# A change to a kernel

A Trainium2 kernel in raw Bass. Each change is traced through the code before it is run; then its result is given, and at the end why.

## The inputs

From the reference program:

~~~python
D_MODEL = 1024
BATCH = 1
SEQ = 256
DEPTH = 2
N_META = 16
BLOCK = 128
WINDOW = 128
RET_HEADS = 8
RET_QK_DIM = D_MODEL // 16
RET_V_DIM = D_MODEL // 8
ATT_Q_HEADS = 8
ATT_KV_HEADS = 2
ATT_GROUP = ATT_Q_HEADS // ATT_KV_HEADS
ATT_HEAD_DIM = D_MODEL // 16
ROPE_DIM = ATT_HEAD_DIM // 4
ROPE_THETA = 500000.0
XPOS_THETA = 10000.0
D_FF = 4 * D_MODEL
EPS = 1e-6
NEG_INF = -1e30
RET_QK = RET_HEADS * RET_QK_DIM
RET_V = RET_HEADS * RET_V_DIM
ATT_Q = ATT_Q_HEADS * ATT_HEAD_DIM
ATT_KV = ATT_KV_HEADS * ATT_HEAD_DIM
SPLITS = (RET_QK, RET_QK, RET_V, RET_V, ATT_Q, ATT_KV, ATT_KV, D_MODEL, D_MODEL)
D_IN = sum(SPLITS)
DEPTH_2 = 1
HEAD_DIM = 64
N_HEADS = D_MODEL // HEAD_DIM
N_HEADS_SB = N_HEADS // 2
N_HEADS_DIL = N_HEADS - N_HEADS_SB
D_SB = N_HEADS_SB * HEAD_DIM
D_DIL = N_HEADS_DIL * HEAD_DIM
DIL_PATTERNS = ((128, 1), (512, 4), (2048, 16))
N_BUCKETS = 32
MAX_DISTANCE = 2048
N_EXPERTS = 16
N_GROUPS = 4
EXPERTS_PER_GROUP = N_EXPERTS // N_GROUPS
def setup_inputs(seed=0):
    out = dict(first_inputs(seed))
    for name, value in second_inputs(seed + 1).items():
        if name != "x":
            out[name + "_2"] = value
    return out
def setup_inputs(seed=0):
    import zlib
    import numpy as np
    out = dict(_drawn_inputs(seed))
    spreads = {}
    factors = {'attn_sink': 8.0, 'g_sb_2': 4.657, 'g_dil_2': 4.711, 'ln2_b_2': 2.721, 'b_router_2': 6.099}
    for name, (base, spread) in spreads.items():
        noise = np.random.default_rng([zlib.crc32(name.encode()), seed]).standard_normal(out[name].shape)
        drawn = base * np.exp(spread * noise) if base else spread * noise
        out[name] = __import__('jax').numpy.asarray(drawn.astype(out[name].dtype))
    for name, factor in factors.items():
        out[name] = (out[name] * factor).astype(out[name].dtype)
    return out
~~~

## The kernel

This version passes the check below. Parts that the changes do not touch are left out, as marked.

~~~python
from contextlib import ExitStack
import concourse.bass as bass
from concourse import mybir
F32 = mybir.dt.float32
F32R = mybir.dt.float32r
ALU = mybir.AluOpType
ACT = mybir.ActivationFunctionType
AX = mybir.AxisListType
D = 1024
SEQ = 256
META = 16
TOK = SEQ + META
LAYERS = 2
KT = D // 128
PAIRS = 4
D_FF = 4 * D
FF_HALVES = 2
FF_BLOCKS = D_FF // 128 // FF_HALVES
EXPERTS = 16
TILES = [(0, 128), (128, 128), (256, TOK - 256)]
SPAN = 2 * TOK
ALPHA = 2.0 ** 0.25
RMS_EPS, HEAD_EPS, LN_EPS = 1e-6, 1e-6, 1e-5
NEG = -1e30
SLOTS = 4
G_GATE, G_SIG, G_RET, G_ATT = 0, 2, 6, 10
G_RETO, G_ATTO, G_MIX, G_FF = 12, 14, 15, 17
G_HALF = 8
G_LAYER = 33
G_QKV = LAYERS * G_LAYER
G_OUT = G_QKV + 6
G_EXP = G_OUT + 2
G_END = G_EXP + 6 * EXPERTS
GROUPS = G_END + 1
A_GATE, A_SIG, A_RET, A_ATT, A_RETO, A_ATTO, A_MIX, A_FF = 0, 4, 12, 20, 23, 27, 31, 35
A_HALF = 12
A_LAYER = 59
A_QKV = LAYERS * A_LAYER
A_OUT = A_QKV + 12
A_EXP = A_OUT + 4
C_GAIN, C_DECAY, C_SINK, C_LAYER = 0, 32, 48, 56
C_LN, C_GHEAD, C_BROUTER, C_SECOND = 0, 32, 40, 56
LN_SETS = 6
def load_exp_ln(nc, act):
    act.add_instruction(mybir.InstLoadActFuncSet(
        name=nc.get_next_instruction_name(), engine=mybir.EngineType.Activation,
        act_func_set_id=LN_SETS, ins=[], outs=[]))
def build_program(nc, weights, h_in, layer_par, second_par, rope, toeplitz, att_mask, squares,
                  stick, bias_map, bias_add, rel_bias, w_router, tie_order, lanes, ln_rows, out):
    with ExitStack() as ctx:
        def sb(name, shape, dt=F32):
            return ctx.enter_context(nc.sbuf_tensor(name, shape, dt))
        def sem(name):
            return ctx.enter_context(nc.semaphore(name))
# ... lines 55 to 58 left out
        wide = sb("wide", [128, KT, TOK])
        x_hi = sb("x_hi", [128, KT, TOK], F32R)
        x_lo = sb("x_lo", [128, KT, TOK], F32R)
        f_hi = sb("f_hi", [128, FF_BLOCKS, TOK], F32R)
        f_lo = sb("f_lo", [128, FF_BLOCKS, TOK], F32R)
        gates = sb("gates", [128, 3 * KT, TOK])
        q_att = sb("q_att", [128, PAIRS, TOK])
        raw_qk = sb("raw_qk", [128, 2, TOK])
        raw_v = sb("raw_v", [128, 2, TOK])
        q_rot = sb("q_rot", [128, TOK])
        k_rot = sb("k_rot", [128, TOK])
        v_tok = sb("v_tok", [128, 2, 3, 128])
# ... lines 71 to 74 left out
        head_bias = probs[:, 0:8 * 384].rearrange("p (h n) -> p h n", h=8)
        head_sq = sb("head_sq", [128, 2, TOK])
        head_rstd = sb("head_rstd", [128, 2, TOK])
        head_y = sb("head_y", [128, 2, TOK])
        row_sum = sb("row_sum", [128, TOK])
        rstd = sb("rstd", [128, TOK])
        small = sb("small", [128, 2, 4, 4])
# ... lines 82 to 85 left out
        par2 = sb("par2", [128, C_SECOND])
# ... lines 87 to 89 left out
        sq = sb("sq", [128, 10, 128])
        tri = sb("tri", [128, 2, 384])
        eps = sb("eps", [128, 2])
        def two_tiles(t):
            axes = "p a n -> p (a n)"
            return t[:, :, :].rearrange(axes)[:, 0:2 * 384].rearrange("p (j n) -> p j n", j=2)
        prob_flat = two_tiles(q_att)
        prob_tf = two_tiles(dist)
        log_rest = two_tiles(mask)
        start = gates[:, :, :].rearrange("p a n -> p (a n)")
        bmap, badd, brow = start[0:32, 0:512], start[0:8, 512:1024], start[0:8, 1024:1536]
        relb = sb("relb", [32, 8])
        wr = sb("wr", [128, KT, EXPERTS])
# ... lines 103 to 110 left out
        bias_dram = nc.dram_tensor("bias_dram", (8, 512), F32).ap()
        PERM_R, PERM_A, CENTER, IDENT, ONES_D, ONES_HEAD, ONES_HALF, AFTER, ALL_ONES, FLIP = range(10)
        banks = ctx.enter_context(nc.psum_tensor("banks", [128, 8, 512], F32))
        lin = [banks[:, i, :] for i in range(2)]
        ps = [banks[:, 2 + i, :] for i in range(6)]
        def flat(t):
            return t[:, :, :].rearrange("p a n -> p (a n)")
        ROW = D
        tok_hi, tok_lo = flat(f_hi)[:, 0:2 * ROW], flat(f_lo)[:, 0:2 * ROW]
        out_hi, out_lo = flat(f_hi)[:, 2 * ROW:3 * ROW], flat(f_lo)[:, 2 * ROW:3 * ROW]
        PAIR = 2 * 128
# ... lines 122 to 143 left out
        bias_s = sem("bias_s")
# ... lines 145 to 167 left out
        s_stage, s_vt, s_v, s_z = sem("s_stage"), sem("s_vt"), sem("s_v"), sem("s_z")
        s_abs, s_log, s_L, s_btw, s_arg, s_a, s_am = [sem("s_" + n) for n in ("abs", "log", "L", "btw", "arg", "a", "am")]
        s_o, s_sq, s_var, s_rs, s_y, s_hi, s_lo = [sem("s_" + n) for n in ("o", "sq", "var", "rs", "y", "hi", "lo")]
        d_S, d_max, d_exp, d_prob, d_pt, d_ptc = [sem("d_" + n) for n in ("S", "max", "exp", "prob", "pt", "ptc")]
# ... lines 172 to 197 left out
        N_CONST = 12
        TURNS, TAKES = (17, 19, 21, 22), (19, 21, 22, 23)
        block = ctx.enter_context(nc.Block())
        def at(t, i, n=TOK, p=slice(0, 128), c0=0):
            if type(i) is int:
                return t[p, i, c0:c0 + n]
            return t[p, bass.ds(i, 1), c0:c0 + n].rearrange("p a n -> p (a n)")
        def col(t, i):
            return t[:, bass.ds(i, 1)] if type(i) is not int else t[:, i:i + 1]
# ... lines 207 to 245 left out
        def _(pe):
# ... lines 247 to 261 left out
            def chunk(g, s, bank, a, rhs, kts, n, first=True, last=True, split_k=None):
                pe.wait_ge(split_ready, g * SLOTS + (s + 1 + SLOTS))
                if first:
                    pe.wait_ge(acc_free[bank], a + 1)
                chunk_mm(g, s, bank, rhs, kts, n, first, last, split_k=split_k)
            def group(g, a, rhs, n, split_k=None):
                for s in range(SLOTS):
                    chunk(g, s, s % 2, a + s // 2, rhs, range(KT), n, split_k=split_k if s == 0 else None)
            def pre_norm(l, which):
                for k in range(KT):
                    pe.wait_ge(norm_sq, (l * 2 + which) * KT + (k + 1))
                    mm = pe.matmul(ps[0][:, 0:TOK], sq[:, ONES_D, :], wide[:, k, :], start=k == 0, stop=k == KT - 1)
                mm.then_inc(norm_bc, 1)
            def post_norm(l, which):
                pe.wait_ge(norm_sum, l * 2 + (which + 1))
                pe.matmul(ps[0][:, 0:TOK], sq[:, ONES_D, :], row_sum[:, 0:TOK], start=True, stop=True)\
                    .then_inc(norm_bc, 1)
            X = (x_hi, x_lo)
            FF = (f_hi, f_lo)
# ... lines 281 to 283 left out
            with pe.Fori(0, LAYERS) as l:
                G = l * G_LAYER
                A = l * A_LAYER
# ... lines 287 to 340 left out
                def reto_chunk(i, s):
                    pe.wait_ge(y_lo, (l + 1) * 2 * PAIRS)
                    chunk(G + G_RETO + i, s, s % 2, A + A_RETO + i * 2 + s // 2, FF, range(KT), TOK)
# ... lines 344 to 393 left out
                post_norm(l, 1)
            with pe.Fori(0, 6) as i:
                group(i + G_QKV, i * 2 + A_QKV, X, SEQ, (x1_lo, 0))
            def stage_values(u):
                pe.wait_ge(s_stage, u + 1)
                for t in range(2):
                    mm = pe.matmul(ps[2][:, t * 128:(t + 1) * 128], raw_v[:, 0, t * 128:(t + 1) * 128],
                                   sq[:, IDENT, :], start=True, stop=True)
                mm.then_inc(s_vt, 1)
            def head_output(u, ready):
                pe.wait_ge(s_v, u + 1)
                for j in range(2):
                    p = slice(64 * j, 64 * j + 64)
                    pe.wait_ge(ready, ready_at(u, j))
                    pe.matmul(ps[4][p, 0:SEQ], v_tok[:, 0, 0, p], prob_tf[:, j, 0:SEQ], start=True, stop=False)
                    mm = pe.matmul(ps[4][p, 128:SEQ], v_tok[:, 0, 1, p], prob_tf[:, j, SEQ:384],
                                   start=False, stop=True)
                mm.then_inc(s_o, 1)
                pe.wait_ge(s_sq, u + 1)
                pe.matmul(ps[5][:, 0:SEQ], sq[:, ONES_HALF, :], head_sq[:, 0, 0:SEQ], start=True, stop=True)\
                    .then_inc(s_var, 1)
            with pe.Fori(0, PAIRS) as u:
                def ready_at(u, j):
                    return u * 2 + j + 1
                stage_values(u)
                for j in range(2):
                    p = slice(64 * j, 64 * j + 64)
                    pe.matmul(ps[j][:, 0:SEQ], raw_qk[p, 1, 0:128], raw_qk[p, 0, 0:SEQ], start=True, stop=True)
                    pe.matmul(ps[j][:, SEQ:384], raw_qk[p, 1, 128:SEQ], raw_qk[p, 0, 128:SEQ],
                              start=True, stop=True).then_inc(s_z, 1)
                for j in range(2):
                    pe.wait_ge(s_L, u * 2 + j + 1)
                    L = log_rest[:, j, :]
                    pe.matmul(ps[j][:, 0:SEQ], sq[:, AFTER, :], L[:, 0:SEQ], start=True, stop=False)
                    pe.matmul(ps[j][:, 128:SEQ], sq[:, ALL_ONES, :], L[:, SEQ:384], start=False, stop=True)
                    pe.matmul(ps[j][:, SEQ:384], sq[:, AFTER, :], L[:, SEQ:384], start=True, stop=True)\
                        .then_inc(s_btw, 1)
                head_output(u, s_am)
            pe.wait_ge(bias_s, 32)
            with pe.Fori(0, PAIRS) as n:
                def ready_at(u, j):
                    return (u - PAIRS) * 2 + j + 1
                u = n + PAIRS
                stage_values(u)
                for j in range(2):
                    p = slice(64 * j, 64 * j + 64)
                    pe.matmul(ps[j][:, 0:384], sq[:, FLIP, :], at(head_bias, n * 2 + j, 384),
                              start=True, stop=False)
                    pe.matmul(ps[j][:, 0:128], raw_qk[p, 0, 0:128], raw_qk[p, 1, 0:128],
                              start=False, stop=False)
                    pe.matmul(ps[j][:, 128:384], raw_qk[p, 0, 128:SEQ], raw_qk[p, 1, 0:SEQ],
                              start=False, stop=True).then_inc(d_S, 1)
                for j in range(2):
                    pe.wait_ge(d_prob, n * 2 + j + 1)
                    P = prob_flat[:, j, :]
                    pe.transpose(ps[j][:, 0:128], P[:, 0:128], sq[:, IDENT, :])
                    pe.transpose(ps[j][:, 128:256], P[:, 128:256], sq[:, IDENT, :])
                    pe.transpose(ps[j][:, 256:384], P[:, 256:384], sq[:, IDENT, :]).then_inc(d_pt, 1)
                head_output(u, d_ptc)
            pe.wait_ge(s_lo, 2 * PAIRS)
            with pe.Fori(0, 2) as i:
                group(i + G_OUT, i * 2 + A_OUT, X, SEQ)
            def layer_norm(k):
                pe.wait_ge(ln_s1, k + 1)
                pe.matmul(ps[0][:, 0:SEQ], sq[:, ONES_D, :], row_sum[:, 0:SEQ], start=True, stop=True)\
                    .then_inc(ln_mean, 1)
                pe.wait_ge(ln_s2, k + 1)
                pe.matmul(ps[1][:, 0:SEQ], sq[:, ONES_D, :], row_sum[:, 0:SEQ], start=True, stop=True)\
                    .then_inc(ln_var, 1)
# ... lines 463 to 498 left out
            def gather(j):
                src = (tok_hi, tok_lo)[j // 2]
                for i in range(KT // 2):
                    k = i + KT // 2 * (j % 2)
                    for t in range(2):
                        mm = pe.matmul(two_banks[0][:, i * PAIR:(i + 1) * PAIR],
                                       src[:, t * ROW + k * 128:t * ROW + (k + 1) * 128], sel[t],
                                       start=t == 0, stop=t == 1)
                mm.then_inc(gathered, 1)
            def scatter():
                for t in range(2):
                    for src in (out_lo, out_hi):
                        for b in range(2):
                            mm = pe.matmul(banks[:, 4 + 2 * t + b, :], sel_t[t],
                                           src[:, b * 512:(b + 1) * 512], start=False, stop=False,
                                           skip_group_check=True)
                mm.then_inc(scattered, 1)
            def experts(p):
# ... lines 517 to 522 left out
                with pe.Fori(0, EXPERTS // 2) as pair:
                    for q in range(2):
                        E = pair * 2 + (q + EXPERTS * p)
                        def rows(n, hi, lo, x0, dst):
                            s, k = n % SLOTS, n % KT
                            pe.wait_ge(split_ready,
                                       (pair * 12 + (base + 6 * q + n // SLOTS)) * SLOTS + (s + 1 + SLOTS))
                            wh, wl = [w[:, s, :, :].rearrange("p k m -> p (k m)") for w in (w_hi, w_lo)]
                            steps = [(lo, wh), (hi, wl), (hi, wh)]
                            for i, (x, w) in enumerate(steps):
                                for b in range(2):
                                    mm = pe.matmul(banks[:, 2 * dst + b, :], x[:, k, x0:x0 + 128],
                                                   w[:, b * 512:(b + 1) * 512],
                                                   start=k == 0 and i == 0, stop=k == KT - 1 and i == 2)
                            mm.then_inc(chunk_done, 1)
# ... lines 538 to 586 left out
        def _(act):
            A_ = nc.scalar.activation
            def split(g, s):
                act.wait_ge(landed[s], (g + 1) * 16)
                act.wait_ge(chunk_done, g * SLOTS + (s + 1))
                A_(w_hi[:, s, :, :], raw[:, s, :, :], ACT.Copy).then_inc(hi_ready, 1)
            def ahead(g, s):
                split(g + (s + 2) // SLOTS, (s + 2) % SLOTS)
            def product(g, s):
                act.wait_ge(chunk_done, g * SLOTS + (s + 1 + SLOTS))
            def power_half(dst, src, scale, bias):
                A_(dst, src, ACT.Ln, scale=scale, bias=bias)
                act.drain()
                return A_(dst, dst, ACT.Exp, scale=-0.5)
            def evac(g, s, dst, func=ACT.Copy, scale=1.0):
                product(g, s)
                return A_(dst, lin[s % 2][:, 0:TOK], func, scale=scale)
            def squares(w):
                for k in range(KT):
                    act.wait_ge(h_ready, w * KT + (k + 1))
                    A_(wide[:, k, :], h[:, k, :], ACT.Square).then_inc(norm_sq, 1)
# ... lines 608 to 610 left out
            with act.Fori(0, LAYERS) as l:
                G = l * G_LAYER
# ... lines 613 to 657 left out
                for s in range(SLOTS):
# ... lines 659 to 665 left out
                    else:
                        A_(q_att[:, s - 2, :], lin[s % 2][:, 0:TOK], ACT.Copy).then_inc(acc_free[s % 2], 1)
                for s in range(SLOTS):
                    g = G + G_ATT + 1
                    ahead(g, s)
                    if s < 2:
                        product(g, s)
                        A_(q_att[:, s + 2, :], lin[s % 2][:, 0:TOK], ACT.Copy).then_inc(acc_free[s % 2], 1)
                act.wait_ge(a_vt, l + 1)
                A_(v_tok[:, 0, 0:2, :], ps[2][:, 0:256].rearrange("p (t n) -> p t n", t=2), ACT.Copy)
                A_(v_tok[0:16, 0, 2, :], ps[2][0:16, 256:384], ACT.Copy).then_inc(a_v, 1)
                act.drain()
                with act.Fori(0, PAIRS // 2) as i:
                    for q in range(2):
                        u = l * PAIRS + i * 2 + q
                        A_(raw_qk[:, 0, :], at(q_att, i * 2 + q), ACT.Copy).then_inc(a_stage, 1)
                        for j in range(2):
                            act.wait_ge(a_max, u * 2 + j + 1)
# ... lines 684 to 702 left out
                for s in range(SLOTS):
                    ahead(G + G_ATTO, s)
                    for k in (2 * s, 2 * s + 1):
                        act.wait_ge(m_ready, l * KT + k + 1)
                        A_(x_hi[:, k, :], wide[:, k, :], ACT.Copy).then_inc(m_hi, 1)
                with act.Fori(0, 2) as i:
                    for s in range(SLOTS):
                        ahead(G + G_MIX + i, s)
                        if s == 0:
                            act.wait_ge(m_lo, (l + 1) * KT)
                        evac(G + G_MIX + i, s, at(wide, i * 4 + s)).then_inc(acc_free[s % 2], 1)
                        act.drain().then_inc(mix_ready, 1)
                act.wait_ge(norm_bc, l * 4 + 2)
                power_half(rstd[:, :], ps[0][:, 0:TOK], 1.0, eps[:, 0:1]).then_inc(norm_rstd, 1)
                squares(l * 2 + 1)
                act.wait_ge(norm_bc, l * 4 + 3)
                power_half(rstd[:, :], ps[0][:, 0:TOK], 1.0, eps[:, 0:1]).then_inc(norm_rstd, 1)
                for k in range(KT):
                    act.wait_ge(u_ready, (l * 2 + 1) * KT + k + 1)
                    A_(x_hi[:, k, :], wide[:, k, :], ACT.Copy).then_inc(u_hi, 1)
                with act.Fori(0, FF_HALVES) as f:
                    with act.Fori(0, 4) as i:
                        for s in range(SLOTS):
                            ahead(G + G_FF + f * G_HALF + i, s)
                            act.wait_ge(f_act, (l * FF_HALVES + f) * FF_BLOCKS + i * 4 + (s + 1))
                            A_(at(f_hi, i * 4 + s), head_y[:, s % 2, :], ACT.Copy).then_inc(f_hi_s, 1)
                    with act.Fori(0, 4) as i:
                        for s in range(SLOTS):
                            ahead(G + G_FF + 4 + f * G_HALF + i, s)
                act.wait_ge(norm_bc, l * 4 + 4)
                power_half(rstd[:, :], ps[0][:, 0:TOK], 1.0, eps[:, 0:1]).then_inc(norm_rstd, 1)
            for k in range(KT):
                act.wait_ge(h_ready, 2 * LAYERS * KT + k + 1)
                A_(x_hi[:, k, 0:SEQ], h[:, k, META:TOK], ACT.Copy).then_inc(x1_hi, 1)
            with act.Fori(0, 6) as i:
                for s in range(SLOTS):
                    ahead(i + G_QKV, s)
                    product(i + G_QKV, s)
                    A_(at(gates, i * 4 + s, SEQ), lin[s % 2][:, 0:SEQ], ACT.Copy).then_inc(acc_free[s % 2], 1)
            act.drain()
            def stage(block0, u):
                A_(raw_qk[:, 0, 0:SEQ], at(gates, block0, SEQ), ACT.Copy, scale=0.125)
                A_(raw_qk[:, 1, 0:SEQ], at(gates, block0 + 1, SEQ), ACT.Copy)
                A_(raw_v[:, 0, 0:SEQ], at(gates, block0 + 2, SEQ), ACT.Copy)
                act.drain().then_inc(s_stage, 1)
                act.wait_ge(s_vt, u + 1)
                A_(v_tok[:, 0, 0:2, :], ps[2][:, 0:256].rearrange("p (t n) -> p t n", t=2), ACT.Copy)\
                    .then_inc(s_v, 1)
            def finish(u):
                act.wait_ge(s_o, u + 1)
                A_(head_sq[:, 0, 0:SEQ], ps[4][:, 0:SEQ], ACT.Square).then_inc(s_sq, 1)
                act.wait_ge(s_var, u + 1)
                power_half(head_rstd[:, 0, 0:SEQ], ps[5][:, 0:SEQ], 1.0, eps[:, 0:1]).then_inc(s_rs, 1)
                act.wait_ge(s_y, u + 1)
                A_(at(x_hi, u, SEQ), head_y[:, 0, 0:SEQ], ACT.Copy).then_inc(s_hi, 1)
                act.wait_ge(s_lo, u + 1)
            with act.Fori(0, PAIRS) as u:
                stage(u * 3, u)
                for j in range(2):
                    act.wait_ge(s_z, u * 2 + j + 1)
                    t = prob_flat[:, j, :]
                    A_(t, ps[j][:, 0:384], ACT.Abs)
                    act.drain()
                    A_(t, t, ACT.Exp, scale=-1.0)
                    act.drain()
                    A_(t, t, ACT.Ln, bias=1.0).then_inc(s_log, 1)
                for j in range(2):
                    act.wait_ge(s_arg, u * 2 + j + 1)
                    A_(prob_tf[:, j, :], prob_flat[:, j, :], ACT.Exp).then_inc(s_a, 1)
                finish(u)
            with act.Fori(0, PAIRS) as n:
                u = n + PAIRS
                stage(n * 3 + 12, u)
                for j in range(2):
                    act.wait_ge(d_max, n * 2 + j + 1)
                    P = prob_flat[:, j, :]
                    A_(P[:, 0:128], ps[j][:, 0:128], ACT.Exp, bias=small[:, j, 1, 0:1], accum_out=small[:, j, 2, 0:1])
                    A_(P[:, 128:384], ps[j][:, 128:384], ACT.Exp, bias=small[:, j, 1, 1:2],
                       accum_out=small[:, j, 2, 1:2]).then_inc(d_exp, 1)
                for j in range(2):
                    act.wait_ge(d_pt, n * 2 + j + 1)
                    T = prob_tf[:, j, :]
                    A_(T, ps[j][:, 0:384], ACT.Copy).then_inc(d_ptc, 1)
                finish(u)
            with act.Fori(0, 2) as i:
                for s in range(SLOTS):
                    ahead(i + G_OUT, s)
            def layer_norm(k):
                act.wait_ge(ln_c, k + 1)
                A_(gates[:, 0:KT, 0:SEQ], wide[:, :, 0:SEQ], ACT.Square).then_inc(ln_sq, 1)
                act.wait_ge(ln_var, k + 1)
                power_half(rstd[:, 0:SEQ], ps[1][:, 0:SEQ], 1.0, eps[:, 1:2]).then_inc(ln_rs, 1)
            layer_norm(0)
            act.wait_ge(ln_out, 1)
# ... lines 797 to 802 left out
            for e in range(EXPERTS):
                act.wait_ge(rt_bc, e + 1)
                A_(gates[:, e, 0:SEQ], lin[e % 2][:, 0:SEQ], ACT.Copy).then_inc(rt_all, 1)
            def experts(p):
                base = G_EXP + p * (G_END - G_EXP)
                def take_x(j, P):
                    act.wait_ge(gathered, P * 4 + (j + 1))
                    dst = (slot_x_hi, slot_x_lo)[j // 2].rearrange("p k n -> p (k n)")
                    A_(dst[:, ROW * (j % 2):ROW * (j % 2) + ROW], two_banks[0], ACT.Copy).then_inc(x_got, 1)
                for j in range(4):
                    take_x(j, 9 * p)
                with act.Fori(0, EXPERTS // 2) as pair:
                    for q in range(2):
                        E = pair * 2 + (q + EXPERTS * p)
# ... lines 817 to 840 left out
            act.wait_ge(var_ready, 1)
            power_half(moments[:, :, 2:3], moments[:, :, 1:2], 1.0, eps[:, 1:2]).then_inc(fin_rstd, 1)
        @block.vector
        def _(dve):
            TT, TS, STT = nc.vector.tensor_tensor, nc.vector.tensor_scalar, nc.vector.scalar_tensor_tensor
            def split(g, s):
                dve.wait_ge(hi_ready, g * SLOTS + (s + 1))
                TT(w_lo[:, s, :, :], raw[:, s, :, :], w_hi[:, s, :, :], ALU.subtract).then_inc(split_ready, 1)
            def ahead(g, s):
                split(g + (s + 2) // SLOTS, (s + 2) % SLOTS)
            def product(g, s):
                dve.wait_ge(chunk_done, g * SLOTS + (s + 1 + SLOTS))
            def scaled_input(w, which, gain):
                dve.wait_ge(norm_rstd, w + 1)
                def lower(k):
                    dve.wait_ge(u_hi, which * KT + k + 1)
                    TT(x_lo[:, k, :], wide[:, k, :], x_hi[:, k, :], ALU.subtract).then_inc(u_lo, 1)
                for k in range(KT):
                    STT(wide[:, k, :], h[:, k, :], lay[:, gain + k:gain + k + 1], rstd[:, :],
# ... lines 860 to 865 left out
            def add_square(v, b):
                TT(head_sq[:, b, :], v, v, ALU.mult)
                dve.drain()
                TT(row_sum[:, :], row_sum[:, :], head_sq[:, b, :], ALU.add)
            def add_normed(w, gain):
                dve.drain().then_inc(norm_sum, 1)
                dve.wait_ge(norm_rstd, w + 1)
                for k0 in (0, KT // 2):
                    ks = range(k0, k0 + KT // 2)
                    for k in ks:
                        STT(wide[:, k, :], wide[:, k, :], lay[:, gain + k:gain + k + 1], rstd[:, :],
                            ALU.mult, ALU.mult)
                    dve.drain()
                    for k in ks:
                        TT(h[:, k, :], h[:, k, :], wide[:, k, :], ALU.add).then_inc(h_ready, 1)
                dve.drain()
            def rope(dst, raw_in, turned, tab):
                TT(head_sq[:, 0, :], raw_in, rope_t[:, tab, :], ALU.mult)
                TT(head_sq[:, 1, :], turned, rope_t[:, tab + 1, :], ALU.mult)
                dve.drain()
                return TT(dst, head_sq[:, 0, :], head_sq[:, 1, :], ALU.add)
# ... lines 887 to 900 left out
            with dve.Fori(0, LAYERS) as l:
                G = l * G_LAYER
# ... lines 903 to 953 left out
                def reto(i, s):
                    ahead(G + G_RETO + i, s)
                    product(G + G_RETO + i, s)
                    TT(at(wide, i * 4 + s), lin[s % 2][:, 0:TOK], at(gates, i * 4 + (s + KT)), ALU.mult)\
                        .then_inc(acc_free[s % 2], 1)
# ... lines 959 to 991 left out
                def mix_lower(ks):
                    for k in ks:
                        dve.wait_ge(m_hi, l * KT + k + 1)
                        TT(x_lo[:, k, :], wide[:, k, :], x_hi[:, k, :], ALU.subtract).then_inc(m_lo, 1)
                    dve.drain()
                for s in range(SLOTS):
# ... lines 998 to 1019 left out
                with dve.Fori(0, FF_HALVES) as f:
                    with dve.Fori(0, 4) as i:
                        g = G + G_FF + f * G_HALF + i
                        n = (l * FF_HALVES + f) * FF_BLOCKS + i * 4
                        for s in range(SLOTS):
                            ahead(g, s)
                            product(g, s)
                            dst = head_y[:, s % 2, :]
                            TS(dst, lin[s % 2][:, 0:TOK], 0.0, None, ALU.max).then_inc(acc_free[s % 2], 1)
                            dve.drain()
                            TT(dst, dst, dst, ALU.mult).then_inc(f_act, 1)
                            dve.wait_ge(f_hi_s, n + (s + 1))
                            TT(at(f_lo, i * 4 + s), dst, at(f_hi, i * 4 + s), ALU.subtract).then_inc(f_lo_s, 1)
                            dve.drain()
                    dve.memset(row_sum[:, :], 0.0)
                    with dve.Fori(0, 4) as i:
                        g = G + G_FF + 4 + f * G_HALF + i
                        for s in range(SLOTS):
                            ahead(g, s)
                            if s % 2 == 1:
                                product(g, s)
                                b = s // 2
                                dst = at(wide, i * 2 + b)
                                TT(dst, lin[b][:, 0:TOK], dst, ALU.add).then_inc(acc_free[b], 1)
                                dve.drain()
                                add_square(dst, b)
                    dve.drain()
                add_normed(l * 4 + 3, C_GAIN + 24)
            for k in range(KT):
                dve.wait_ge(x1_hi, k + 1)
                TT(x_lo[:, k, 0:SEQ], h[:, k, META:TOK], x_hi[:, k, 0:SEQ], ALU.subtract).then_inc(x1_lo, 1)
            dve.drain()
            with dve.Fori(0, 6) as i:
                for s in range(SLOTS):
                    ahead(i + G_QKV, s)
            def finish(u):
                dve.wait_ge(s_rs, u + 1)
                STT(head_y[:, 0, 0:SEQ], ps[4][:, 0:SEQ], col(par2, u + C_GHEAD), head_rstd[:, 0, 0:SEQ],
                    ALU.mult, ALU.mult).then_inc(s_y, 1)
                dve.wait_ge(s_hi, u + 1)
                TT(at(x_lo, u, SEQ), head_y[:, 0, 0:SEQ], at(x_hi, u, SEQ), ALU.subtract).then_inc(s_lo, 1)
                dve.drain()
            with dve.Fori(0, PAIRS) as u:
                for j in range(2):
                    dve.wait_ge(s_log, u * 2 + j + 1)
                    sp_ = prob_flat[:, j, :]
                    L = log_rest[:, j, :]
# ... lines 1067 to 1069 left out
                    STT(sp_, ps[j][:, 0:384], 0.0, sp_, ALU.min, ALU.subtract)
                    dve.drain().then_inc(s_L, 1)
                for j in range(2):
                    dve.wait_ge(s_btw, u * 2 + j + 1)
                    TT(prob_flat[:, j, :], prob_flat[:, j, :], ps[j][:, 0:384], ALU.add).then_inc(s_arg, 1)
                for j in range(2):
                    dve.wait_ge(s_a, u * 2 + j + 1)
                    TT(prob_tf[:, j, :], prob_tf[:, j, :], tri[:, 0, :], ALU.mult).then_inc(s_am, 1)
                finish(u)
            with dve.Fori(0, PAIRS) as n:
                u = n + PAIRS
                for j in range(2):
                    dve.wait_ge(d_S, n * 2 + j + 1)
                    nc.vector.tensor_reduce(small[:, j, 0, 0:1], ps[j][:, 0:128], AX.X, ALU.max)
                    nc.vector.tensor_reduce(small[:, j, 0, 1:2], ps[j][:, 128:384], AX.X, ALU.max)
                    dve.drain()
                    TS(small[:, j, 1, 0:2], small[:, j, 0, 0:2], -1.0, None, ALU.mult).then_inc(d_max, 1)
                for j in range(2):
                    dve.wait_ge(d_exp, n * 2 + j + 1)
                    P = prob_flat[:, j, :]
                    nc.vector.reciprocal(small[:, j, 2, 0:2], small[:, j, 2, 0:2])
                    dve.drain()
                    TS(P[:, 0:128], P[:, 0:128], small[:, j, 2, 0:1], None, ALU.mult)
                    TS(P[:, 128:384], P[:, 128:384], small[:, j, 2, 1:2], None, ALU.mult)
                    dve.drain().then_inc(d_prob, 1)
                finish(u)
            with dve.Fori(0, 2) as i:
                for s in range(SLOTS):
                    ahead(i + G_OUT, s)
# ... lines 1099 to 1103 left out
            def layer_norm(k, dst):
                nc.vector.tensor_reduce(row_sum[:, 0:SEQ], wide[:, :, 0:SEQ].rearrange("p k n -> p n k"),
                                        AX.X, ALU.add).then_inc(ln_s1, 1)
                dve.wait_ge(ln_mean, k + 1)
                for t in range(KT):
# ... lines 1109 to 1111 left out
                nc.vector.tensor_reduce(row_sum[:, 0:SEQ], gates[:, 0:KT, 0:SEQ].rearrange("p k n -> p n k"),
                                        AX.X, ALU.add).then_inc(ln_s2, 1)
                dve.wait_ge(ln_rs, k + 1)
                for t in range(KT):
# ... lines 1116 to 1156 left out
            for t in range(2):
                R = lambda i, n=16: rt[:, t, i, 0:n]
# ... lines 1159 to 1201 left out
            def experts(p):
                base = G_EXP + p * (G_END - G_EXP)
                def select(pair):
                    for i in range(2):
                        for t in range(2):
                            TS(sel[t][:, 128 * i:128 * i + 128], lane[:, 2 + 128 * p:130 + 128 * p],
                               col(slot_of[:, t, :], pair * 2 + i), None, ALU.is_equal)
                    dve.drain().then_inc(sel_ready, 1)
# ... lines 1210 to 1212 left out
                with dve.Fori(0, EXPERTS // 2) as pair:
                    for q in range(2):
                        e = pair * 2 + q
                        E = pair * 2 + (q + EXPERTS * p)
# ... lines 1217 to 1273 left out
_INS = ["weights", "h_in", "layer_par", "second_par", "rope", "toeplitz", "att_mask", "squares", "stick",
        "bias_map", "bias_add", "rel_bias", "w_router", "tie_order", "lanes", "ln_rows"]
def feature_blocks(v):
    import numpy as np
    v = np.asarray(v)
    return np.moveaxis(v.reshape(*v.shape[:-1], -1, 128), -1, 0)
# ... lines 1280 to 1282 left out
    def tile_rows(w):
        return w.reshape(-1, 128, w.shape[-1]).transpose(1, 0, 2)
    def put(at, w, block, k0=0):
        weights[at] = w[:, k0:k0 + KT, block * 128:(block + 1) * 128].reshape(128, -1)
    for l in range(LAYERS):
        at = l * G_LAYER * SLOTS
# ... lines 1289 to 1332 left out
def bucket(dist):
    import math
    import numpy as np
    d = np.maximum(dist, 0)
    ratio = np.log(np.maximum(d, 1).astype(np.float32) / np.float32(16)) / np.float32(math.log(2048 / 16))
    large = np.minimum(16 + (ratio * np.float32(16)).astype(np.int32), 31)
    return np.where(d < 16, d, large)
def tables():
# ... lines 1341 to 1345 left out
    for at, (theta, dim) in ((0, (10000.0, 64)), (4, (500000.0, 16))):
# ... lines 1347 to 1352 left out
        for n, t in enumerate((cos / 8, sin / 8, cos, sin)):
            rope[:, at + n] = np.tile(t, (2, 1))
# ... lines 1355 to 1375 left out
    add = np.where(times > 0, np.log(np.maximum(times, 1)), NEG).astype(f)
    bias_add = np.tile(add, (8, 1))
    own, other = np.arange(4)[:, None], np.arange(4)[None, :]
    tie_order = np.tile((other < own).astype(f).ravel(), (128, 4))
    lanes = np.concatenate([np.arange(128)[:, None] + [[0, 128]], np.tile(np.arange(SEQ), (128, 1))], 1).astype(f)
    return dict(rope=rope, toeplitz=toeplitz, att_mask=att_mask, squares=np.ascontiguousarray(squares),
                stick=stick, bias_map=bias_map, bias_add=bias_add, tie_order=tie_order, lanes=lanes)
def kernel(**inputs):
# ... lines 1384 to 1405 left out
    args = [nc.dram_tensor(n, a.shape, mybir.dt.from_np(a.dtype), kind="ExternalInput").ap()
            for n, a in arrays.items()]
    args.append(nc.dram_tensor("y_out", (2, 128, D), F32, kind="ExternalOutput").ap())
# ... lines 1409 to 1412 left out
~~~

## The check

Each version is built for the chip and then run in the instruction-level simulator with its race detector on. The run must end, and the outputs must be finite and agree with the reference within bounds. A version can fail by a data race, a semaphore race, a deadlock, NaN or inf, wrong values, a read of memory that it has not written, or a refusal by the build. The simulator fills memory that was never written with NaN and refuses most reads of bytes that still belong to an earlier tile.

## Change 1, to the kernel above

~~~diff
--- before.py
+++ after.py
@@ -96,6 +96,9 @@
         prob_flat = two_tiles(q_att)
         prob_tf = two_tiles(dist)
         log_rest = two_tiles(mask)
+        dil_flat, dil_tf = [wide[:, :, :].rearrange("p a n -> p (a n)")[:, i * 768:(i + 1) * 768]
+                            .rearrange("p (j n) -> p j n", j=2) for i in range(2)]
+        staged_q, staged_k = (raw_qk[:, 0, :], q_rot[:, :]), (raw_qk[:, 1, :], k_rot[:, :])
         start = gates[:, :, :].rearrange("p a n -> p (a n)")
         bmap, badd, brow = start[0:32, 0:512], start[0:8, 512:1024], start[0:8, 1024:1536]
         relb = sb("relb", [32, 8])
@@ -394,33 +397,40 @@
                 post_norm(l, 1)
             with pe.Fori(0, 6) as i:
                 group(i + G_QKV, i * 2 + A_QKV, X, SEQ, (x1_lo, 0))
-            def stage_values(u):
-                pe.wait_ge(s_stage, u + 1)
+            def stage_values(u, kind):
+                pe.wait_ge(s_stage, u * 2 + (kind + 1))
                 for t in range(2):
-                    mm = pe.matmul(ps[2][:, t * 128:(t + 1) * 128], raw_v[:, 0, t * 128:(t + 1) * 128],
-                                   sq[:, IDENT, :], start=True, stop=True)
+                    mm = pe.matmul(ps[2][:, kind * SEQ + t * 128:kind * SEQ + (t + 1) * 128],
+                                   raw_v[:, kind, t * 128:(t + 1) * 128], sq[:, IDENT, :], start=True, stop=True)
                 mm.then_inc(s_vt, 1)
-            def head_output(u, ready):
-                pe.wait_ge(s_v, u + 1)
+            def head_output(u, kind, ready, weights_t):
+                pe.wait_ge(s_v, u * 2 + (kind + 1))
                 for j in range(2):
                     p = slice(64 * j, 64 * j + 64)
-                    pe.wait_ge(ready, ready_at(u, j))
-                    pe.matmul(ps[4][p, 0:SEQ], v_tok[:, 0, 0, p], prob_tf[:, j, 0:SEQ], start=True, stop=False)
-                    mm = pe.matmul(ps[4][p, 128:SEQ], v_tok[:, 0, 1, p], prob_tf[:, j, SEQ:384],
+                    pe.wait_ge(ready, u * 2 + (j + 1))
+                    pe.matmul(ps[4 - kind][p, 0:SEQ], v_tok[:, kind, 0, p], weights_t[:, j, 0:SEQ],
+                              start=True, stop=False)
+                    mm = pe.matmul(ps[4 - kind][p, 128:SEQ], v_tok[:, kind, 1, p], weights_t[:, j, SEQ:384],
                                    start=False, stop=True)
                 mm.then_inc(s_o, 1)
-                pe.wait_ge(s_sq, u + 1)
-                pe.matmul(ps[5][:, 0:SEQ], sq[:, ONES_HALF, :], head_sq[:, 0, 0:SEQ], start=True, stop=True)\
-                    .then_inc(s_var, 1)
             with pe.Fori(0, PAIRS) as u:
-                def ready_at(u, j):
-                    return u * 2 + j + 1
-                stage_values(u)
+                for kind in range(2):
+                    stage_values(u, kind)
                 for j in range(2):
                     p = slice(64 * j, 64 * j + 64)
-                    pe.matmul(ps[j][:, 0:SEQ], raw_qk[p, 1, 0:128], raw_qk[p, 0, 0:SEQ], start=True, stop=True)
-                    pe.matmul(ps[j][:, SEQ:384], raw_qk[p, 1, 128:SEQ], raw_qk[p, 0, 128:SEQ],
-                              start=True, stop=True).then_inc(s_z, 1)
+                    q, k = staged_q[0], staged_k[0]
+                    pe.matmul(ps[j][:, 0:SEQ], k[p, 0:128], q[p, 0:SEQ], start=True, stop=True)
+                    pe.matmul(ps[j][:, SEQ:384], k[p, 128:SEQ], q[p, 128:SEQ], start=True, stop=True)\
+                        .then_inc(s_z, 1)
+                for j in range(2):
+                    p = slice(64 * j, 64 * j + 64)
+                    q, k = staged_q[1], staged_k[1]
+                    pe.wait_ge(bias_s, 32)
+                    pe.matmul(lin[j][:, 0:384], sq[:, FLIP, :], at(head_bias, u * 2 + j, 384),
+                              start=True, stop=False)
+                    pe.matmul(lin[j][:, 0:128], q[p, 0:128], k[p, 0:128], start=False, stop=False)
+                    pe.matmul(lin[j][:, 128:384], q[p, 128:SEQ], k[p, 0:SEQ], start=False, stop=True)\
+                        .then_inc(d_S, 1)
                 for j in range(2):
                     pe.wait_ge(s_L, u * 2 + j + 1)
                     L = log_rest[:, j, :]
@@ -428,28 +438,18 @@
                     pe.matmul(ps[j][:, 128:SEQ], sq[:, ALL_ONES, :], L[:, SEQ:384], start=False, stop=True)
                     pe.matmul(ps[j][:, SEQ:384], sq[:, AFTER, :], L[:, SEQ:384], start=True, stop=True)\
                         .then_inc(s_btw, 1)
-                head_output(u, s_am)
-            pe.wait_ge(bias_s, 32)
-            with pe.Fori(0, PAIRS) as n:
-                def ready_at(u, j):
-                    return (u - PAIRS) * 2 + j + 1
-                u = n + PAIRS
-                stage_values(u)
-                for j in range(2):
-                    p = slice(64 * j, 64 * j + 64)
-                    pe.matmul(ps[j][:, 0:384], sq[:, FLIP, :], at(head_bias, n * 2 + j, 384),
-                              start=True, stop=False)
-                    pe.matmul(ps[j][:, 0:128], raw_qk[p, 0, 0:128], raw_qk[p, 1, 0:128],
-                              start=False, stop=False)
-                    pe.matmul(ps[j][:, 128:384], raw_qk[p, 0, 128:SEQ], raw_qk[p, 1, 0:SEQ],
-                              start=False, stop=True).then_inc(d_S, 1)
-                for j in range(2):
-                    pe.wait_ge(d_prob, n * 2 + j + 1)
-                    P = prob_flat[:, j, :]
-                    pe.transpose(ps[j][:, 0:128], P[:, 0:128], sq[:, IDENT, :])
-                    pe.transpose(ps[j][:, 128:256], P[:, 128:256], sq[:, IDENT, :])
-                    pe.transpose(ps[j][:, 256:384], P[:, 256:384], sq[:, IDENT, :]).then_inc(d_pt, 1)
-                head_output(u, d_ptc)
+                for j in range(2):
+                    pe.wait_ge(d_prob, u * 2 + j + 1)
+                    P = dil_flat[:, j, :]
+                    pe.transpose(lin[j][:, 0:128], P[:, 0:128], sq[:, IDENT, :])
+                    pe.transpose(lin[j][:, 128:256], P[:, 128:256], sq[:, IDENT, :])
+                    pe.transpose(lin[j][:, 256:384], P[:, 256:384], sq[:, IDENT, :]).then_inc(d_pt, 1)
+                head_output(u, 0, s_am, prob_tf)
+                head_output(u, 1, d_ptc, dil_tf)
+                for kind in range(2):
+                    pe.wait_ge(s_sq, u * 2 + (kind + 1))
+                    pe.matmul(ps[5][:, kind * SEQ:(kind + 1) * SEQ], sq[:, ONES_HALF, :], head_sq[:, kind, 0:SEQ],
+                              start=True, stop=True).then_inc(s_var, 1)
             pe.wait_ge(s_lo, 2 * PAIRS)
             with pe.Fori(0, 2) as i:
                 group(i + G_OUT, i * 2 + A_OUT, X, SEQ)
@@ -740,50 +740,48 @@
                     product(i + G_QKV, s)
                     A_(at(gates, i * 4 + s, SEQ), lin[s % 2][:, 0:SEQ], ACT.Copy).then_inc(acc_free[s % 2], 1)
             act.drain()
-            def stage(block0, u):
-                A_(raw_qk[:, 0, 0:SEQ], at(gates, block0, SEQ), ACT.Copy, scale=0.125)
-                A_(raw_qk[:, 1, 0:SEQ], at(gates, block0 + 1, SEQ), ACT.Copy)
-                A_(raw_v[:, 0, 0:SEQ], at(gates, block0 + 2, SEQ), ACT.Copy)
-                act.drain().then_inc(s_stage, 1)
-                act.wait_ge(s_vt, u + 1)
-                A_(v_tok[:, 0, 0:2, :], ps[2][:, 0:256].rearrange("p (t n) -> p t n", t=2), ACT.Copy)\
-                    .then_inc(s_v, 1)
-            def finish(u):
-                act.wait_ge(s_o, u + 1)
-                A_(head_sq[:, 0, 0:SEQ], ps[4][:, 0:SEQ], ACT.Square).then_inc(s_sq, 1)
-                act.wait_ge(s_var, u + 1)
-                power_half(head_rstd[:, 0, 0:SEQ], ps[5][:, 0:SEQ], 1.0, eps[:, 0:1]).then_inc(s_rs, 1)
-                act.wait_ge(s_y, u + 1)
-                A_(at(x_hi, u, SEQ), head_y[:, 0, 0:SEQ], ACT.Copy).then_inc(s_hi, 1)
-                act.wait_ge(s_lo, u + 1)
             with act.Fori(0, PAIRS) as u:
-                stage(u * 3, u)
+                for kind in range(2):
+                    block0 = u * 3 + 12 * kind
+                    A_(staged_q[kind][:, 0:SEQ], at(gates, block0, SEQ), ACT.Copy, scale=0.125)
+                    A_(staged_k[kind][:, 0:SEQ], at(gates, block0 + 1, SEQ), ACT.Copy)
+                    A_(raw_v[:, kind, 0:SEQ], at(gates, block0 + 2, SEQ), ACT.Copy)
+                    act.drain().then_inc(s_stage, 1)
+                for kind in range(2):
+                    act.wait_ge(s_vt, u * 2 + (kind + 1))
+                    A_(v_tok[:, kind, 0:2, :], ps[2][:, kind * SEQ:(kind + 1) * SEQ]
+                       .rearrange("p (t n) -> p t n", t=2), ACT.Copy).then_inc(s_v, 1)
                 for j in range(2):
                     act.wait_ge(s_z, u * 2 + j + 1)
-                    t = prob_flat[:, j, :]
-                    A_(t, ps[j][:, 0:384], ACT.Abs)
-                    act.drain()
-                    A_(t, t, ACT.Exp, scale=-1.0)
-                    act.drain()
-                    A_(t, t, ACT.Ln, bias=1.0).then_inc(s_log, 1)
+                    A_(prob_flat[:, j, :], ps[j][:, 0:384], ACT.Abs)
+                act.drain()
+                for j in range(2):
+                    A_(prob_flat[:, j, :], prob_flat[:, j, :], ACT.Exp, scale=-1.0)
+                act.drain()
+                for j in range(2):
+                    A_(prob_flat[:, j, :], prob_flat[:, j, :], ACT.Ln, bias=1.0).then_inc(s_log, 1)
+                for j in range(2):
+                    act.wait_ge(d_max, u * 2 + j + 1)
+                    P = dil_flat[:, j, :]
+                    A_(P[:, 0:128], lin[j][:, 0:128], ACT.Exp, bias=small[:, j, 1, 0:1], accum_out=small[:, j, 2, 0:1])
+                    A_(P[:, 128:384], lin[j][:, 128:384], ACT.Exp, bias=small[:, j, 1, 1:2],
+                       accum_out=small[:, j, 2, 1:2]).then_inc(d_exp, 1)
                 for j in range(2):
                     act.wait_ge(s_arg, u * 2 + j + 1)
                     A_(prob_tf[:, j, :], prob_flat[:, j, :], ACT.Exp).then_inc(s_a, 1)
-                finish(u)
-            with act.Fori(0, PAIRS) as n:
-                u = n + PAIRS
-                stage(n * 3 + 12, u)
-                for j in range(2):
-                    act.wait_ge(d_max, n * 2 + j + 1)
-                    P = prob_flat[:, j, :]
-                    A_(P[:, 0:128], ps[j][:, 0:128], ACT.Exp, bias=small[:, j, 1, 0:1], accum_out=small[:, j, 2, 0:1])
-                    A_(P[:, 128:384], ps[j][:, 128:384], ACT.Exp, bias=small[:, j, 1, 1:2],
-                       accum_out=small[:, j, 2, 1:2]).then_inc(d_exp, 1)
-                for j in range(2):
-                    act.wait_ge(d_pt, n * 2 + j + 1)
-                    T = prob_tf[:, j, :]
-                    A_(T, ps[j][:, 0:384], ACT.Copy).then_inc(d_ptc, 1)
-                finish(u)
+                for j in range(2):
+                    act.wait_ge(d_pt, u * 2 + j + 1)
+                    A_(dil_tf[:, j, :], lin[j][:, 0:384], ACT.Copy).then_inc(d_ptc, 1)
+                for kind in range(2):
+                    act.wait_ge(s_o, u * 2 + (kind + 1))
+                    A_(head_sq[:, kind, 0:SEQ], ps[4 - kind][:, 0:SEQ], ACT.Square).then_inc(s_sq, 1)
+                for kind in range(2):
+                    act.wait_ge(s_var, u * 2 + (kind + 1))
+                    power_half(head_rstd[:, kind, 0:SEQ], ps[5][:, kind * SEQ:(kind + 1) * SEQ], 1.0, eps[:, 0:1])\
+                        .then_inc(s_rs, 1)
+                for kind in range(2):
+                    act.wait_ge(s_y, u * 2 + (kind + 1))
+                    A_(at(x_hi, u + 4 * kind, SEQ), head_y[:, kind, 0:SEQ], ACT.Copy).then_inc(s_hi, 1)
             with act.Fori(0, 2) as i:
                 for s in range(SLOTS):
                     ahead(i + G_OUT, s)
@@ -1052,14 +1050,13 @@
             with dve.Fori(0, 6) as i:
                 for s in range(SLOTS):
                     ahead(i + G_QKV, s)
-            def finish(u):
-                dve.wait_ge(s_rs, u + 1)
-                STT(head_y[:, 0, 0:SEQ], ps[4][:, 0:SEQ], col(par2, u + C_GHEAD), head_rstd[:, 0, 0:SEQ],
-                    ALU.mult, ALU.mult).then_inc(s_y, 1)
-                dve.wait_ge(s_hi, u + 1)
-                TT(at(x_lo, u, SEQ), head_y[:, 0, 0:SEQ], at(x_hi, u, SEQ), ALU.subtract).then_inc(s_lo, 1)
-                dve.drain()
             with dve.Fori(0, PAIRS) as u:
+                for j in range(2):
+                    dve.wait_ge(d_S, u * 2 + j + 1)
+                    nc.vector.tensor_reduce(small[:, j, 0, 0:1], lin[j][:, 0:128], AX.X, ALU.max)
+                    nc.vector.tensor_reduce(small[:, j, 0, 1:2], lin[j][:, 128:384], AX.X, ALU.max)
+                    dve.drain()
+                    TS(small[:, j, 1, 0:2], small[:, j, 0, 0:2], -1.0, None, ALU.mult).then_inc(d_max, 1)
                 for j in range(2):
                     dve.wait_ge(s_log, u * 2 + j + 1)
                     sp_ = prob_flat[:, j, :]
@@ -1070,29 +1067,28 @@
                     STT(sp_, ps[j][:, 0:384], 0.0, sp_, ALU.min, ALU.subtract)
                     dve.drain().then_inc(s_L, 1)
                 for j in range(2):
-                    dve.wait_ge(s_btw, u * 2 + j + 1)
-                    TT(prob_flat[:, j, :], prob_flat[:, j, :], ps[j][:, 0:384], ALU.add).then_inc(s_arg, 1)
-                for j in range(2):
-                    dve.wait_ge(s_a, u * 2 + j + 1)
-                    TT(prob_tf[:, j, :], prob_tf[:, j, :], tri[:, 0, :], ALU.mult).then_inc(s_am, 1)
-                finish(u)
-            with dve.Fori(0, PAIRS) as n:
-                u = n + PAIRS
-                for j in range(2):
-                    dve.wait_ge(d_S, n * 2 + j + 1)
-                    nc.vector.tensor_reduce(small[:, j, 0, 0:1], ps[j][:, 0:128], AX.X, ALU.max)
-                    nc.vector.tensor_reduce(small[:, j, 0, 1:2], ps[j][:, 128:384], AX.X, ALU.max)
-                    dve.drain()
-                    TS(small[:, j, 1, 0:2], small[:, j, 0, 0:2], -1.0, None, ALU.mult).then_inc(d_max, 1)
-                for j in range(2):
-                    dve.wait_ge(d_exp, n * 2 + j + 1)
-                    P = prob_flat[:, j, :]
+                    dve.wait_ge(d_exp, u * 2 + j + 1)
+                    P = dil_flat[:, j, :]
                     nc.vector.reciprocal(small[:, j, 2, 0:2], small[:, j, 2, 0:2])
                     dve.drain()
                     TS(P[:, 0:128], P[:, 0:128], small[:, j, 2, 0:1], None, ALU.mult)
                     TS(P[:, 128:384], P[:, 128:384], small[:, j, 2, 1:2], None, ALU.mult)
                     dve.drain().then_inc(d_prob, 1)
-                finish(u)
+                for j in range(2):
+                    dve.wait_ge(s_btw, u * 2 + j + 1)
+                    TT(prob_flat[:, j, :], prob_flat[:, j, :], ps[j][:, 0:384], ALU.add).then_inc(s_arg, 1)
+                for j in range(2):
+                    dve.wait_ge(s_a, u * 2 + j + 1)
+                    TT(prob_tf[:, j, :], prob_tf[:, j, :], tri[:, 0, :], ALU.mult).then_inc(s_am, 1)
+                for kind in range(2):
+                    dve.wait_ge(s_rs, u * 2 + (kind + 1))
+                    STT(head_y[:, kind, 0:SEQ], ps[4 - kind][:, 0:SEQ], col(par2, u + (C_GHEAD + 4 * kind)),
+                        head_rstd[:, kind, 0:SEQ], ALU.mult, ALU.mult).then_inc(s_y, 1)
+                for kind in range(2):
+                    dve.wait_ge(s_hi, u * 2 + (kind + 1))
+                    TT(at(x_lo, u + 4 * kind, SEQ), head_y[:, kind, 0:SEQ], at(x_hi, u + 4 * kind, SEQ),
+                       ALU.subtract).then_inc(s_lo, 1)
+                dve.drain()
             with dve.Fori(0, 2) as i:
                 for s in range(SLOTS):
                     ahead(i + G_OUT, s)
~~~

### Trace

1. Hunks in order.
 - Setup: new views `dil_flat`, `dil_tf` over `wide` (elements 0:768 and 768:1536 of 8*272 = 2176), and `staged_q`, `staged_k` over `raw_qk` slots 0 and 1, `q_rot`, `k_rot`.
 - PE: `stage_values(u, kind)` writes `ps[2][:, kind*256...]`. `head_output` writes `ps[4 - kind]`. Dilated scores move to `lin[j]`, the two loops become one, and the variance matmuls write `ps[5]` halves. Semaphores: s_stage, s_vt, s_v, s_z, bias_s, d_S, s_L, s_btw, d_prob, d_pt, s_am, d_ptc, s_o, s_sq, s_var.
 - ACT: both kinds staged first, then both `v_tok` copies, then the merged body. The `s_lo` wait is gone.
 - DVE: dilated max first, then stick-breaking, then both finishes in `head_y`, `head_rstd`, `x_lo` slots `u + 4*kind`.

2. Views and indices. Two runs of 768 end at 1536 of 2176. Gate blocks are `u * 3 + 12 * kind` plus 0..2, so u=0 gives 0..2 and 12..14, and u=3 gives 9..11 and 21..23 of 24. `par2` columns are 32+u+4*kind, at most 39, and C_BROUTER is 40. `ps[2]` and `ps[5]` take 2*256 = 512 fp32, exactly one bank. All are in range. No new memory is allocated.

3. First use of the borrowed buffers. `wide` was last used by DVE in `add_normed`. ACT's first write to `dil_flat` follows `act.wait_ge(d_max, u * 2 + j + 1)`, which DVE raises after that work and its drain. `lin` was last read by ACT's QKV evacuations. PE's scores follow s_stage, raised by an ACT drain after those reads. `q_rot` and `k_rot` belong to the attention in the layer loop, partly unseen. PE's later feed-forward and QKV products stand between, and ACT's staging follows them through `product`. `head_bias` in `probs` is covered by `pe.wait_ge(bias_s, 32)`, moved ahead of its first read. Its loader is not printed.

4. Semaphore counts. s_stage, s_vt, s_v, s_o, s_sq, s_var, s_rs, s_y, s_hi and s_lo rise twice a trip. The waits are u*2+1 and u*2+2: 1, 2 at u=0; 5, 6 at u=2; 7, 8 at u=3. PE's final `s_lo` wait of 2*PAIRS = 8 matches. The s_z, d_S, s_log, d_max, s_L, d_exp, d_prob, s_btw, s_arg, s_a, s_am, d_pt and d_ptc waits are u*2+j+1, also two increments a trip. `head_output` waits u*2+j+1 on s_am or d_ptc, which agrees.

5. Could the merged order deadlock? At u=0 PE raises s_z and d_S with no wait beyond staging and bias. DVE takes d_S and raises d_max. ACT goes s_z, s_log, then d_max to d_exp. DVE goes s_log to s_L, then d_exp to d_prob. PE takes s_L to s_btw, then d_prob to d_pt. DVE takes s_btw to s_arg, ACT raises s_a, DVE raises s_am. ACT takes d_pt to d_ptc. PE then outputs both kinds, ACT squares both, PE does both variances, ACT both roots, DVE both s_y, ACT both s_hi, DVE both s_lo. There is no cycle.

6. Does dropping ACT's `s_lo` wait free something early? At trip u+1 ACT rewrites the staged q and k. PE's reads ended before s_z and d_S, which ACT passed (d_S through d_max). `raw_v` reads ended before s_vt. `v_tok` reads, and PE's `prob_tf` and `dil_tf` reads, ended before s_o. `head_sq` reads ended before s_var, `head_rstd` reads before s_y. `head_y` is rewritten by DVE itself after its drain, and ACT's read of it ended before s_hi. `small` row 1 is rewritten after DVE took d_exp. Each is closed by the semaphore named.

7. Banks `ps[0]`, `ps[1]`, `lin`. ACT's Abs read of `ps[j]` precedes s_log, DVE's STT follows it, and PE rewrites only after s_L. DVE's reduces of `lin[j]` precede d_max, ACT's exponentials follow, and PE transposes after d_prob. For j=0 and j=1 the banks differ. These are ordered.

8. `ps[2]`: is the read of half 0 ordered against the write of half 1? PE runs `stage_values(0)`: wait s_stage>=1, two matmuls into columns 0:256, s_vt=1. Then `stage_values(1)`: wait s_stage>=2, two matmuls into columns 256:512, s_vt=2. ACT raises s_stage to 1, copies kind 1, raises s_stage to 2, and goes straight to `act.wait_ge(s_vt, u * 2 + (kind + 1))` with kind=0, value 1. It then reads `ps[2][:, 0:256]`. PE's kind 1 matmuls need only s_stage=2, which ACT has just raised. ACT's read needs only s_vt=1, which the kind 0 matmuls gave. Nothing orders them. Both touch partitions 0:128 of one 2 KiB bank. The Trainium skill, on PSUM, says a TensorE write and a ScalarE read in the same bank and quadrant at once raise PSUM_COLLISION, even at disjoint columns, and that guarding must be by bank.

9. Is the overlap realistic? By the time ACT finishes three kind 1 copies and a drain, PE has probably long finished kind 0, so s_vt is already 1. The s_stage=2 increment then releases PE, while ACT itself proceeds at once. The two start nearly together at u=0 and every later trip. In the old code `ps[2]` was written once per trip, with ACT waiting for that write before reading.

10. `ps[5]`: the same question. ACT issues both Squares before either s_var wait. PE writes `ps[5][:, 0:256]`, raises s_var to 1, waits s_sq>=2, and writes `ps[5][:, 256:512]`. ACT on s_var>=1 runs `power_half`, whose Ln reads `ps[5][:, 0:256]`. The kind 1 matmul does not wait for that Ln. This is a second unordered pair of a PE write and an ACT read in one bank.

11. `ps[4]` and `ps[3]`. Kind 1 output goes to `ps[3]` while ACT squares `ps[4]`: different banks. DVE reads `ps[4]` after s_rs, which follows ACT's square of it. DVE's read of `ps[4]` can meet ACT's root reading `ps[5]`: different banks again. No conflict.

12. Values. The accumulation starts in `ps[2]` and `ps[5]` clear only the written bits of the bank, and the other half is a finished sum, so its data stays. The order of the arithmetic is unchanged. No value fault is visible.

13. Weighing. Counts, indices, reuse across trips and progress all close. What stays open is `ps[2]` in the first merged trip, then `ps[5]`: halves of one bank split between two engines with no wait between the ACT read of kind 0 and the PE write of kind 1. The forecast is a data race in the form of a PSUM bank conflict, met first on `ps[2]` at u=0. The remaining chance of a pass lies in the detector judging by bytes rather than banks.

Verdict before the run: it fails with a data race (chance of passing: 13 in 100).

### Result

The version failed with a data race.

~~~text
PsumBankConflict: PSUM bank conflict (core 0): Activation READ(banks) and the earlier PE WRITE(banks) both use PSUM bank 4, partitions 0-31, and nothing orders them: the earlier instruction is PE instruction #7289 and engine Activation is only synchronized with PE instructions through #7287.
Prior Instruction I-1941 :  PE Matmult out=[dt.float32@banks_set+2432:[[4096, 128], [1, 128]]] in=[dt.float32@sq_set+384:[[1280, 128], [1, 128]], dt.float32@raw_v_set+400:[[544, 128], [1, 128]]] start_tensor_calc=True stop_tensor_calc=True tile_size=(128, 128) tile_position=(0, 0)  update:S[s_vt]++1
Current Instruction I-4789 : ACT Activation wait:S[s_vt]>=R[Activation_tmp_4786] out=[dt.float32@v_tok_set:[[768, 128], [1, 256]]] in=[dt.float32@banks_set+2048:[[4096, 128], [1, 256]], 0, 1, 0] func=ActivationFunctionType.Copy  update:S[s_v]++1
~~~

## Trying a fix

Step 8 found this fault: bank 4 is `ps[2]`. PE #7289 writes kind 1's columns 384:512, while ACT's copy at 2048 is synchronized only through #7287. A repair can make ACT await both products, and likewise for step 10's `ps[5]`.

~~~diff
--- before.py
+++ after.py
@@ -749,5 +749,5 @@
                     act.drain().then_inc(s_stage, 1)
                 for kind in range(2):
-                    act.wait_ge(s_vt, u * 2 + (kind + 1))
+                    act.wait_ge(s_vt, u * 2 + 2)
                     A_(v_tok[:, kind, 0:2, :], ps[2][:, kind * SEQ:(kind + 1) * SEQ]
                        .rearrange("p (t n) -> p t n", t=2), ACT.Copy).then_inc(s_v, 1)
@@ -777,5 +777,5 @@
                     A_(head_sq[:, kind, 0:SEQ], ps[4 - kind][:, 0:SEQ], ACT.Square).then_inc(s_sq, 1)
                 for kind in range(2):
-                    act.wait_ge(s_var, u * 2 + (kind + 1))
+                    act.wait_ge(s_var, u * 2 + 2)
                     power_half(head_rstd[:, kind, 0:SEQ], ps[5][:, kind * SEQ:(kind + 1) * SEQ], 1.0, eps[:, 0:1])\
                         .then_inc(s_rs, 1)
~~~

ACT now reads `ps[2]` and `ps[5]` only after both PE writes of the trip, and the next trip's writes follow ACT's later `s_stage` and `s_sq` increments. No cycle arises: both `s_stage` and both `s_sq` increments are already issued before the longer waits. The remaining risks are the unprinted bias loader behind the earlier `bias_s` wait and the unprinted last uses of the borrowed buffers, so a pass is likely but not certain. Chance of passing: 85 in 100.

The patched version passed the check.

The pass confirms that both pairs are ordered in the check; the patched version was not run on a chip. It cures the fault, because ACT now reads each shared bank after PE's last write of the trip. It gives up the overlap of ACT's kind 0 read with PE's kind 1 products. PE could instead wait on `s_v` and `s_rs` before its kind 1 writes. The `s_var` hunk was not tested alone. The forecast's doubts about the bias loader and the borrowed buffers concern left-out lines.

## Why change 1 failed

The deciding rule is the one in the PSUM page of the Trainium skill: a TensorE write and a ScalarE read are to be kept apart by bank and quadrant, not by address.

In the earlier passing kernel, `stage` raised `s_stage` once, waited on `s_vt` and copied before any further `s_stage`, so PE could not write again under the read.

A chip would be harmed where the accesses coincide: the page gives error 1004 and wrong data for a colliding read. Whether they coincide in time is not run.

The trace in hindsight. Step 8 decided it, with the right pair, bank and missing order. The result settles the doubt left in step 13: between two engines in PSUM the detector judges by bank and quadrant, not by bytes.

Step 10's second conflict on `ps[5]` holds in the code: both `s_sq` increments precede ACT's Ln, and kind 1's matmul waits for nothing later. The failing run stopped before it, and the patched version closes it together with the first, so no run showed it.

Step 9's timing ("probably long finished kind 0") is a guess the finding does not need. Step 3 rested partly on left-out lines, for the `head_bias` loader and the layer attention.

To carry over. When two serial stages are merged and their results packed into column halves of one PSUM bank, on the same quadrants, check that every ScalarE or VectorE read of one half is ordered against every PE write of the other. The semaphore that announces the half written first does not order its read against the write of the second.
